# Hybrid layer step: gated linear recurrence, windowed attention and gated FFN

A Trainium2 kernel in Tile, and a series of changes to it. Each change is traced through the code, then its result is given.

The kernel runs one layer over 512 prompt tokens and 32 sample tokens, with channels on the partitions: a mixer of a gated linear recurrence and windowed attention, then a gated FFN with a short convolution. The TensorEngine multiplies float32 data that is split into high and low parts, three products per block, and most of the up-projection uses seven products of half matrices. Tiles of one tag share slots: 52 for `S`, 10 for `T`, 5 for `raw`, 2 for `pd`, and 3 and 5 PSUM banks for `psm` and `psx`. Generators and queues (`start_at`, `tick`, `later`, `result`, `slot`) decide where in the code each step between the matmuls stands. Semaphores are derived from the tile accesses, and the TensorEngine keeps the order of the code.

## The inputs

The reference program's inputs, by name, type and shape:

~~~text
x_prompt: float32 [1, 512, 1024]
x_sample: float32 [8, 4, 1024]
state_lru_h: float32 [1, 8, 1024]
state_lru_conv: float32 [1, 8, 3, 1024]
cache_win_k: float32 [1, 8, 128, 2, 128]
cache_win_v: float32 [1, 8, 128, 2, 128]
state_ffn_conv: float32 [1, 8, 2, 8192]
norm_mix_pre: float32 [1, 1024]
norm_mix_post: float32 [1, 1024]
norm_ffn_pre: float32 [1, 1024]
norm_ffn_post: float32 [1, 1024]
w_in: float32 [1, 1024, 4608]
conv_lru_w: float32 [1, 4, 1024]
conv_lru_b: float32 [1, 1024]
lru_wr: float32 [1, 8, 128, 128]
lru_br: float32 [1, 1024]
lru_wi: float32 [1, 8, 128, 128]
lru_bi: float32 [1, 1024]
lru_lambda: float32 [1, 1024]
w_lru_o: float32 [1, 1024, 1024]
w_attn_o: float32 [1, 1024, 1024]
w_out: float32 [1, 1024, 1024]
attn_sink: float32 [1, 8]
rel_bias: float32 [32, 8]
w_up: float32 [1, 1024, 8192]
ffn_conv_w: float32 [1, 3, 8192]
ffn_conv_b: float32 [1, 8192]
w_down: float32 [1, 4096, 1024]
~~~

## The kernel

This version passes the check below. Parts that the changes do not touch are left out, as marked.

~~~python
import math
from contextlib import ExitStack
import numpy as np
import concourse.bass as bass
import concourse.tile as tile
from concourse import mybir
from concourse.masks import make_identity
from concourse._compat import with_exitstack
F32 = mybir.dt.float32
F32R = mybir.dt.float32r
AF = mybir.ActivationFunctionType
ALU = mybir.AluOpType
AX = mybir.AxisListType
P = 128
D = 1024
KD = D // P
SEQ = 512
DB = 8
DT = 4
NS = DB * DT
NT = SEQ + NS
HALF = ((0, 256), (256, NT))
HALF2 = ((0, 272), (272, NT))
HN = 272
BP = SEQ - HN
NH = 8
NKV = 2
HD = 128
WIN = 128
NBK = 32
DFF = 4096
FLAT = SEQ + 7 * DB
FLATU = SEQ + 6 * DB
NEG = -1.0e30
EPS = 1e-6
SCALE = HD ** -0.5
SKEY = 2 * WIN + NKV * NS
S_BUFS = 52
W_BUFS = 12
T_BUFS = 10
RAW_BUFS = 5
SLOT = 568
CH = 4
CHAIN = 10
AHEAD = 4
LOADS = 10
DN_LOADS = 5
APART_S = 30
E_BUFS = 5
RG_APART = 0
APART = ()
DN_BUFS = 2
SUMS = (4, 3)
NORM_TICKS = (3, 1.5)
E_AHEAD = {3: 1, 4: 2, 5: 3, 6: 5, 7: 7}
YS = (0.5, 0.5)
HP = 150
NSTART = (1, 0.5)
X1_DVE = (5, 7)
YA = (0.5, 0.5)
YB = (0.5, 0.5)
EARLY = 4
PLAIN = 6
FIRST = 6
ATTN = (10, 12, 14, 16, 18, 20, 22, 24, 26, 28, 30, 32, 34, 36, 38, 40)
SAMPLE = (38, 42)
GA_TICK = 47
WARM = 7
FIRST_LATE = 55
GATES = (55, 57, 59, 61, 73, 74, 75, 76)
EXPS = (64, 64, 65, 66, 79, 79, 80, 81)
SCANS = (67, 68, 69, 71, 82, 83, 84, 85)
GL_TICK = 85
def _bucket(d):
    n = np.maximum(d, 0)
    nf = np.maximum(n, 1).astype(np.float32)
    large = 16 + (np.log(nf / np.float32(16)) / np.float32(math.log(8.0)) * np.float32(16)).astype(np.int32)
    return np.where(n < 16, n, np.minimum(large, NBK - 1))
# ... lines 79 to 112 left out
def hawk_step(ctx, tc, I, O):
    nc = tc.nc
    act, dve, pool, pe = nc.scalar, nc.vector, nc.gpsimd, nc.tensor
    keep = ctx.enter_context(tc.tile_pool(name="const", bufs=1))
    sp = ctx.enter_context(tc.tile_pool(name="slots", bufs=S_BUFS))
    wp = ctx.enter_context(tc.tile_pool(name="wsplit", bufs=W_BUFS))
    tp = ctx.enter_context(tc.tile_pool(name="temps", bufs=T_BUFS))
    rp = ctx.enter_context(tc.tile_pool(name="raw", bufs=RAW_BUFS))
    smp = ctx.enter_context(tc.tile_pool(name="small", bufs=4))
    psm = ctx.enter_context(tc.tile_pool(name="psm", bufs=3, space=bass.MemoryType.PSUM))
    psx = ctx.enter_context(tc.tile_pool(name="psx", bufs=5, space=bass.MemoryType.PSUM))
    drp = ctx.enter_context(tc.tile_pool(name="scratch", bufs=1, space=bass.MemoryType.DRAM))
    ctx.enter_context(tc.manual_schedule(engines={pe.engine}))
    mixer = ExitStack()
    cp = mixer.enter_context(tc.tile_pool(name="mixer_const", bufs=1))
    mixer.enter_context(tc.manual_schedule(engines={act.engine, dve.engine, pool.engine}))
    def S(name, dt=F32):
        return sp.tile([P, SLOT], dt, tag="s", name=name)
    def T(name, dt=F32):
        return tp.tile([P, FLAT + 4], dt, tag="t", name=name)
    def RAW(name):
        return rp.tile([P, D], F32, tag="raw", name=name)
    def PM(name):
        return psm.tile([P, 512], F32, tag="mm", name=name)
    def PX(name):
        return psx.tile([P, 512], F32, tag="aux", name=name)
    def SM(name, shape, tag="sm"):
        return smp.tile(shape, F32, tag=tag, name=name)
    def f32(ap):
        return ap.bitcast(F32)
    def mm(out, l, r, start, stop):
        pe.matmul(out, l, r, start=start, stop=stop)
    def sub(out, a, b):
        dve.tensor_tensor(out=out, in0=a, in1=b, op=ALU.subtract)
    def mul(out, a, b):
        dve.tensor_tensor(out=out, in0=a, in1=b, op=ALU.mult)
    def add(out, a, b):
        dve.tensor_tensor(out=out, in0=a, in1=b, op=ALU.add)
    def stt(out, a, s_, b, op0, op1):
        dve.scalar_tensor_tensor(out=out, in0=a, scalar=s_, in1=b, op0=op0, op1=op1)
    side, now, serial, late, last = [], [0], [0], [], []
    def start_at(t, gen):
        serial[0] += 1
        side.append([t, serial[0], gen])
    def sides():
        for e in sorted((e for e in side if e[0] <= now[0]), key=lambda e: e[:2]):
            try:
                e[0] = now[0] + (next(e[2]) or 1)
            except StopIteration:
                side.remove(e)
    def tick(target=0, dt=1):
        now[0] += dt
        todo = late[:]
        late.clear()
        split = [wsplit_hi(u) for u in wclaim(target)]
        first = (sides,) if now[0] < FIRST_LATE else ()
        for f in (*first, *todo, *((sides,) if not first else ())):
            f()
        for u in split:
            wsplit_lo(*u)
        for f in last:
            f()
        last.clear()
    def flush():
        while side or late:
            tick()
    ident = keep.tile([P, P], F32, name="ident")
    make_identity(nc, ident)
    ones = keep.tile([P, P], F32, name="ones")
    pool.memset(ones, 1.0)
    epst = keep.tile([P, 1], F32, name="epst")
# ... lines 184 to 203 left out
    def wname(i):
        return "_".join(str(z) for z in order[i])
    def wraw_parts(i, us):
        for u in us:
            nc.sync.dma_start(out=wraw[i][:, 4 * u:4 * u + 4, :], in_=wsrc(order[i])[:, 4 * u:4 * u + 4, :])
    def wload(i, halves=None):
        key = order[i]
        raw = wraw[i] = rp.tile([P, KD, P], F32, tag="raw", name="raw_" + wname(i))
# ... lines 212 to 217 left out
        else:
            nc.sync.dma_start(out=raw, in_=wsrc(key))
    def wclaim(target):
        target = min(target, 2 * len(order))
        for i in range(len(wraw), min(len(order), (target + 1) // 2 + 2)):
# ... lines 223 to 227 left out
    def wsplit_hi(un):
        i, u = un // 2, un % 2
        hl = []
        for x in "hl":
# ... lines 232 to 234 left out
            else:
                t_ = wp.tile([P, 4, P], F32R, tag="w", name=f"w{x}{u}_{wname(i)}")
# ... lines 237 to 240 left out
        return raw, hl
    def wsplit_lo(raw, hl, eng=None):
        (eng or dve).tensor_tensor(out=hl[1], in0=raw, in1=f32(hl[0]), op=ALU.subtract)
    def upto(key, a, look):
        return 2 * (wpos[key] + look) + a + 1
    class Full:
        def __init__(self, name, half=HALF):
            self.name, self.half, self.t = name, half, {}
        def alloc(self, k):
            new = S if k or self.name not in APART else (lambda nm, dt: cp.tile([P, SLOT], dt, name=nm))
            self.t[k] = (new(f"{self.name}H{k}", F32R), new(f"{self.name}L{k}", F32R))
            return self.t[k]
        def get(self, k, a, j):
            lo, hi = self.half[a]
            return self.t[k][j][:, lo:hi]
    class Pairs:
        half = HALF2
        def __init__(self, name):
            self.name, self.t = name, {}
        def get(self, k, a, j):
            if (k // 2, a) not in self.t:
                self.t[k // 2, a] = [S(f"{self.name}{x}{k // 2}_{a}", F32R) for x in "HL"]
            return self.t[k // 2, a][j][:, (k % 2) * HN:(k % 2 + 1) * HN]
    def mmhalf(ps, key, X, a, ks=range(KD), js=range(3)):
# ... lines 265 to 273 left out
        for k in ks:
# ... lines 275 to 278 left out
            mm(ps[:, :n], wl, xh, False, k == KD - 1)
    def step(key, X, a, done, target=None, look=2, quick=False):
        ps = PM("pm" + "_".join(str(z) for z in key) + f"_{a}")
        if quick:
            mmhalf(ps, key, X, a, range(4))
            now[0] += 0.5
            sides()
            mmhalf(ps, key, X, a, range(4, 8))
            done(a, ps)
        else:
            mmhalf(ps, key, X, a)
        tick(upto(key, a, look) if target is None else target, 0.5 if quick else 1)
        if not quick:
            late.append(lambda: done(a, ps))
    xp = I["x_prompt"][0]
    xs = I["x_sample"].rearrange("b t d -> (b t) d")
    TOK = [(i * P, P, xp[i * P:(i + 1) * P, :]) for i in range(4)] + [(SEQ, NS, xs)]
    rows_a = cp.tile([32, P], F32, name="rows_a")
    warm = keep.tile([P, 1], F32, name="warm")
# ... lines 298 to 306 left out
    relx = cp.tile([NBK + 1, NH], F32, name="relx")
# ... lines 308 to 330 left out
    pv = keep.tile([P, 96], F32, name="pv")
# ... lines 332 to 336 left out
    G_PRE, G_POST, G_FPRE, G_FPOST, C_W, C_B, C_BR, C_BI, C_LAM = 0, 8, 16, 24, 32, 64, 72, 80, 88
    dve.tensor_copy(pv[:, 0:8], ps0[:, 0:8])
    def newton_rstd(r, v, s_, sq):
        act.activation(s_, sq, AF.Sqrt, scale=1.0 / D, bias=epst)
        dve.tensor_scalar(v, sq, 1.0 / D, EPS, ALU.mult, ALU.add)
# ... lines 342 to 348 left out
    ss = cp.tile([P, 4, 5], F32, name="ss")
    dve.memset(ss, 1.0)
    rsc = cp.tile([P, 4], F32, name="rsc")
    dg_x = T("dg_x")
    rep = cp.tile([P, NT], F32, name="rep")
    xtd = drp.tile([KD, P, NT], F32, name="xtd")
# ... lines 355 to 364 left out
    def xtile(i, k):
        return xt[i, k // 4][:, (k % 4) * P:(k % 4 + 1) * P]
    def hsplit(k, a, ps):
        g = pv[:, G_PRE + k:G_PRE + k + 1]
        act.activation(h.get(k, a, 0), ps, AF.Copy, scale=g)
        stt(h.get(k, a, 1), ps, g, f32(h.get(k, a, 0)), ALU.mult, ALU.subtract)
    kept_x = []
    def xkeep(ks, lo, hi, src, copy):
        n = hi - lo
        t_ = S(f"xk{ks.start}_{lo}")[:, 0:n * (2 if lo == 0 else 1)]
        copy(t_, src)
        kept_x.append((xtd[ks, :, lo:hi].rearrange("k p n -> p k n"), t_.rearrange("p (k n) -> p k n", n=n)))
    def xspill():
        for o_, t_ in kept_x:
            pool.dma_start(out=o_, in_=t_)
        kept_x.clear()
# ... lines 381 to 387 left out
    def split_a(z, ks):
        for j in ks:
            hsplit(4 * z + j, 0, pta[j][:, z * 256:(z + 1) * 256])
    def keep_a(j):
        xkeep(slice(j, KD, 4), 0, 256, pta[j][:, 0:512], act.copy if j % 2 else dve.tensor_copy)
    ptb = {}
    def keep_b(k):
        xkeep(slice(k, k + 1), 256, NT, ptb.pop(k)[:, :288], act.copy if k % 2 else dve.tensor_copy)
# ... lines 396 to 430 left out
    rows_b = cp.tile([64, P], F32, name="rows_b")
    fv = keep.tile([P, 256], F32, name="fv")
    rows_f = cp.tile([P, 2, P], F32, name="rows_f")
    cc = cp.tile([P, 8], F32, name="cc")
    cneg = cp.tile([P, 8], F32, name="cneg")
    la = cp.tile([P, 8], F32, name="la")
    lz = cp.tile([P, 8], F32, name="lz")
    lz2 = cp.tile([P, 8], F32, name="lz2")
    st_rows = []
    stT = cp.tile([P, KD, 32], F32, name="stT")
# ... lines 441 to 474 left out
    sinkb = cp.tile([P, NH], F32, name="sinkb")
    sink8 = cp.tile([NH, 1], F32, name="sink8")
    hsel = cp.tile([NH, P], F32, name="hsel")
    sinkr = cp.tile([P, 1], F32, name="sinkr")
    lt = cp.tile([P, DB // 2, NH, DT], F32, name="lt")
    rel4 = cp.tile([P, NH], F32, name="rel4")
    biasS = cp.tile([P, 2, SKEY], F32, name="biasS")
    rscr = drp.tile([NH, 3 * WIN], F32, name="rscr")
    rrep = drp.tile([NH, P, 3 * WIN], F32, name="rrep")
# ... lines 484 to 538 left out
    def cache_shift():
        for src, dst in (("cache_win_k", "s_win_k"), ("cache_win_v", "s_win_v")):
            act.dma_start(out=O[dst][0, :, 0:WIN - DT, :, :].rearrange("b j k d -> b (j k d)"),
                           in_=I[src][0, :, DT:WIN, :, :].rearrange("b j k d -> b (j k d)"))
        yield
    qs = cp.tile([P, DB, NH, DT], F32, name="qs")
    kn = cp.tile([P, NKV, NS], F32, name="kn")
    vn = cp.tile([P, NKV, NS], F32, name="vn")
    Q, K, V, A = Full("q"), Full("k"), Full("v"), Full("a")
    def split_ps(X, k, a, ps):
        n = HALF[a][1] - HALF[a][0]
        act.activation(X.get(k, a, 0), ps[:, :n], AF.Copy)
        sub(X.get(k, a, 1), ps[:, :n], f32(X.get(k, a, 0)))
# ... lines 552 to 574 left out
            def scale():
                mul(t_[:, 0:NT], t_[:, 0:NT], rep)
                scaled(kv, t_)
# ... lines 578 to 596 left out
    def v_scaled(kv, v):
        pool.tensor_copy(vn[:, kv, :], v[:, SEQ:NT])
        start_at(now[0] + 1, v_tok(kv, v))
    def k_done(kv, a, ps):
        kv_done(kv, a, ps, "k", k_scaled)
    def v_done(kv, a, ps):
        kv_done(kv, a, ps, "v", v_scaled)
# ... lines 604 to 672 left out
    vnt = cp.tile([NKV * NS, HD], F32, name="vnt")
# ... lines 674 to 755 left out
    stage = cp.tile([P, KD, 36], F32, name="stage")
    L = Full("l", HALF2)
# ... lines 758 to 787 left out
    def gates(c):
# ... lines 789 to 791 left out
        rg[c] = cp.tile([P, SLOT], F32, name=f"rg{c}") if c < RG_APART else S(f"rg{c}")
# ... lines 793 to 811 left out
    def lru_exp(c):
        r = rg[c][:, 0:FLAT]
        t1 = lt_t[c] = T(f"lt{c}")[:, 0:FLAT]
        act.activation(r_t := T(f"th{c}")[:, 0:FLAT], r, AF.Tanh, scale=cc[:, c:c + 1])
        act.activation(r, r, AF.Exp, scale=cneg[:, c:c + 1])
        a2 = t1
        act.activation(a2, r, AF.Square)
        yield
        stt(t1, a2, 1.0, r_t, ALU.add, ALU.mult)
        dve.tensor_scalar(t1, t1, 0.0, None, ALU.max)
        pool.memset(t1[:, 0:1], 1.0)
    def lru_scan(c):
        r, t1, ix = rg[c], lt_t[c], xc[c]
        act.activation(t1, t1, AF.Sqrt)
        mul(ix[:, 0:FLAT], ix[:, 0:FLAT], t1)
        sep = slice(SEQ + 2, FLAT, 7)
        pool.memset(r[:, sep], 0.0)
        pool.tensor_copy(ix[:, sep], stT[:, c, 24:32])
        yield
        hs = T(f"hs{c}")
        dve.tensor_tensor_scan(hs[:, 0:FLAT], r[:, 0:FLAT], ix[:, 0:FLAT], 0.0, ALU.mult, ALU.add)
        yield
        hv = hs[:, SEQ + 3:SEQ + 3 + 7 * DB].rearrange("p (b i) -> p b i", b=DB)
        lh, ll = L.alloc(c)
        oh, ol = (x[:, SEQ:NT].rearrange("p (b t) -> p b t", b=DB) for x in (lh, ll))
        act.activation(lh[:, 0:SEQ], hs[:, 0:SEQ], AF.Copy)
        act.activation(oh, hv[:, :, 0:4], AF.Copy)
        sub(ll[:, 0:SEQ], hs[:, 0:SEQ], f32(lh[:, 0:SEQ]))
        sub(ol, hv[:, :, 0:4], f32(oh))
        pool.tensor_copy(stage[:, c, 27:28], hs[:, SEQ - 1:SEQ])
        pool.tensor_copy(stage[:, c, 28:36], hv[:, :, 3])
    def lru_states():
        o_t = rp.tile([36, D], F32, tag="raw", name="lru_rows")
# ... lines 845 to 854 left out
        yield
    def once(f, *args):
        f(*args)
        yield
# ... lines 859 to 880 left out
    def in_done(c):
        f, z = handlers[c]
        return lambda a, ps: f(z, a, ps)
# ... lines 884 to 915 left out
    sg, gl = {}, {}
    def gate_done(dst, c, name, raw):
        def f(a, ps):
            lo, hi = HALF[a]
            if a == 0:
                dst[c] = S(f"{name}{c}")
            act.activation(dst[c][:, lo:hi], ps[:, :hi - lo], AF.Copy)
            if a == 1 and not (raw and dst is gl):
                late.append(lambda: gate_scale(dst, c))
                if not raw:
                    late.append(lambda: gate_later(dst, c))
        return f
    def gate_scale(dst, c):
        mul(dst[c][:, 0:NT], dst[c][:, 0:NT], rep)
    def gate_apart(dst, c):
        gate_scale(dst, c)
        yield
        gate_later(dst, c)
    def gate_later(dst, c):
        act.activation(dst[c][:, 0:NT], dst[c][:, 0:NT], AF.Sigmoid)
    for z in mix_order:
# ... lines 937 to 942 left out
    def ao_done(c):
        def f(a, ps):
            lo, hi = HALF[a]
            mul(sg[c][:, lo:hi], sg[c][:, lo:hi], ps[:, :hi - lo])
        return f
# ... lines 948 to 960 left out
    M = Pairs("m")
    def lo_done(c):
        def f(a, ps):
            lo, hi = HALF2[a]
            g = gl[c][:, lo:hi]
            mul(g, g, ps[:, :hi - lo])
            pool.tensor_tensor(out=g, in0=g, in1=sg[c][:, lo:hi], op=ALU.add)
            def split_m():
                act.activation(M.get(c, a, 0), g, AF.Copy)
                sub(M.get(c, a, 1), g, f32(M.get(c, a, 0)))
            late.append(split_m)
        return f
# ... lines 973 to 975 left out
    mixer.close()
    def stats(acc, nch, nm, more=None):
        ps = PX("pst_" + nm)
        for z in range(nch):
            mm(ps[:, z:z + 1], acc[:, z * P:(z + 1) * P], ones[:, 0:1], z == 0, more is None and z == nch - 1)
        for z in range(nch if more is not None else 0):
            mm(ps[:, z:z + 1], more[:, z * P:(z + 1) * P], ones[:, 0:1], False, z == nch - 1)
        st = SM("nst_" + nm, [P, 3, 4], "nst")
        v, r, s_ = (st[:, z, :nch] for z in range(3))
        newton_rstd(r, v, s_, ps[:, :nch])
        return r
# ... lines 987 to 992 left out
    def spread(dg, n, nm):
        rep = PX("rep_" + nm)
        mm(rep[:, :n], ones, dg[:, :n], True, True)
        return rep
    def sq_sum(acc, src, n, first, nm):
        if first:
            act.activation(acc[:, :n], src, AF.Square)
            if n % P:
                pool.memset(acc[:, n:n + P - n % P], 0.0)
        else:
            sq = T("sq_" + nm)
            act.activation(sq[:, :n], src, AF.Square)
            add(acc[:, :n], acc[:, :n], sq[:, :n])
    fp = ctx.enter_context(tc.tile_pool(name="ffn", bufs=1))
    pd = ctx.enter_context(tc.tile_pool(name="rawdn", bufs=DN_BUFS))
    trans = ExitStack()
    npool = trans.enter_context(tc.tile_pool(name="norm2", bufs=1))
    parts = {}
    def part_pool(which):
        if not parts:
            trans.close()
            parts["e"] = ctx.enter_context(tc.tile_pool(name="parts", bufs=E_BUFS))
            parts["p"] = ctx.enter_context(tc.tile_pool(name="psums", bufs=2))
        return parts[which]
    def EP(name):
        return part_pool("e").tile([P, HN], F32, tag="e", name=name)
    B = {}
    def operand(nm, k, j):
        if (nm, k // 2) not in B:
            B[nm, k // 2] = [S(f"{nm}{x}{k // 2}", F32R) for x in "HL"]
        return B[nm, k // 2][j][:, (k % 2) * HN:(k % 2 + 1) * HN]
    def operand2(nm, k2, j):
        operand(nm, 2 * k2, j)
        return B[nm, k2][j][:, 0:2 * HN]
    def split_operand(nm, k2, src):
        act.activation(operand2(nm, k2, 0), src, AF.Copy)
        sub(operand2(nm, k2, 1), src, f32(operand2(nm, k2, 0)))
    h2f, mt = {}, [S(f"mt{c}") for c in range(8)]
    x1d = drp.tile([KD, P, NT], F32, name="x1d")
    def h2_half0(c):
        if c // 2 not in h2f:
            h2f[c // 2] = S(f"h2f{c // 2}")
        return h2f[c // 2][:, (c % 2) * HN:(c % 2 + 1) * HN]
    def norm_chain(a, acc):
# ... lines 1037 to 1044 left out
        with tc.high_priority(offset=HP):
            rep = spread(dg, n, f"m{a}")
            acc2 = T(f"accx{a}")
            sq = {}
            def x1_(c):
                return x1[c][:, lo:hi]
            for c in range(0 if a else 8):
                m_ = mt[c][:, lo:hi]
                stt(m_, m_, pv[:, G_POST + c:G_POST + c + 1], rep[:, :n], ALU.mult, ALU.mult)
                pool.tensor_tensor(out=x1_(c), in0=x1_(c), in1=m_, op=ALU.add)
                sq_sum(acc2, x1_(c), n, c == 0, f"x{a}_{c}")
            def sum_up(c):
                add(acc2[:, :n], acc2[:, :n], sq[c][:, :n])
            for g in range(5 if a else 0):
                for c in range(2 * g, 2 * g + 2) if g < 4 else ():
                    m_ = mt[c][:, lo:hi]
                    stt(m_, m_, pv[:, G_POST + c:G_POST + c + 1], rep[:, :n], ALU.mult, ALU.mult)
                    if c not in X1_DVE:
                        pool.tensor_tensor(out=x1_(c), in0=x1_(c), in1=m_, op=ALU.add)
                    else:
                        add(x1_(c), x1_(c), m_)
                for c in range(2 * g - 2, 2 * g) if g else ():
                    sq[c] = acc2 if c == 0 else T(f"sq_x{a}_{c}")
                    act.activation(sq[c][:, :n], x1_(c), AF.Square)
                    if c == 0 and n % P:
                        pool.memset(acc2[:, n:n + P - n % P], 0.0)
                for c in {2: (1,), 3: (2, 3, 4, 5), 4: (6, 7)}.get(g, ()):
                    sum_up(c)
                if g < 4:
                    yield 0.5
        yield NORM_TICKS[a]
        with tc.high_priority(offset=HP):
            r = stats(acc2, nch, f"f{a}")
            yield YS[a]
            dg = diag(r, n, f"f{a}")
        yield YB[a]
        with tc.high_priority(offset=HP):
            rep = spread(dg, n, f"f{a}")
            def normed(c, dst):
                stt(dst, x1[c][:, lo:hi], pv[:, G_FPRE + c:G_FPRE + c + 1], rep[:, :n], ALU.mult, ALU.mult)
            def first(k2):
                return h2f[k2][:, 0:2 * HN]
# ... lines 1087 to 1093 left out
            def second(k2):
                return n2[k2]
            def high(nm, src):
                for k in range(2):
                    act.activation(operand2(nm, k, 0), src(k), AF.Copy)
            def low(nm, src):
                for k in range(2):
                    sub(operand2(nm, k, 1), src(k), f32(operand2(nm, k, 0)))
            for k2 in range(5):
                if k2 < 4:
                    n2[k2] = npool.tile([P, 2 * HN], F32, name=f"h2t{k2}")
# ... lines 1105 to 1129 left out
            for nm, src in (("t3", second), ("t1", first), ("t4", lambda k: first(2 + k))):
# ... lines 1131 to 1133 left out
                yield 0.5
    def out_done(c, acc):
        def f(a, ps):
            lo, hi = HALF2[a]
            n = hi - lo
            if (a, c) != (1, 7):
                act.activation(mt[c][:, lo:hi], ps[:, :n], AF.Copy)
                sq_sum(acc, mt[c][:, lo:hi], n, c == 0, f"wo{a}_{c}")
                return
            with tc.high_priority(offset=4 * HP):
                sq_sum(acc, ps[:, :n], n, False, f"wo{a}_{c}")
                act.activation(mt[c][:, lo:hi], ps[:, :n], AF.Copy)
        return f
    QL = 32 // CH - 1
    XOF = {"a11": "b11", "a12": "b21", "p2": "t2", "p3": "t3", "p1": "t1", "p4": "b22", "a22": "t4"}
    early = [j for p_ in range(EARLY) for j in (p_, 32 + p_)]
    plan, due = [], 0
    ready = {p_: 4 * (p_ - EARLY) + CHAIN + 6 for p_ in range(EARLY)}
    halves_ = [("dn", q, c, a) for q in range(QL) for c in range(8) for a in range(2)]
    for p_ in range(EARLY, 32):
        if p_ < PLAIN:
            todo_ = [("q", j, u, a) for j in (p_, 32 + p_) for u in range(2) for a in range(2)]
            places = [x for x in todo_ if x[2] == x[3] == 1]
        else:
            todo_ = [("s", p_, nm) for nm in XOF]
            places = [x for x in todo_ if x[2] in (("p1", "a22") if p_ > 32 - CH else ("a12", "p3", "p1", "a22"))]
        for x in todo_:
            plan.append(x)
            ready[p_] = len(plan) + CHAIN + 3
            due += x in places
            while due and halves_ and len(plan) >= ready.get(CH * halves_[0][1] + CH - 1, len(plan) + 1):
                plan.append(halves_.pop(0))
                due -= 1
    plan += halves_
    apart = {x[1] for x, y in zip(plan, plan[1:]) if x[0] == "s" and x[2] == "p1" and y[0] == "s"}
    units = [("e", early[z + y], u) for z in range(0, len(early), 2) for u in range(2) for y in range(2)]
    nearly = len(units)
    units += [x[:3] for x in plan if x[0] == "s" or x[3] == 0] + [("dn", QL, c) for c in range(8)]
    raws, usplit, used = {}, {}, [0, 0, 0, 0]
    def needs(key):
        if key[0] in "eq":
            return [("up", key[1], "")]
        if key[0] == "dn":
            return [key]
        _, p_, nm = key
        return {"a11": [("up", p_, "")], "a12": [("up", p_, "")], "p2": [("up", 32 + p_, ""), ("up", p_, "s")],
                "p3": [], "p1": [], "p4": [], "a22": []}[nm]
    def load(key):
        if key in raws:
            return
        nm = "raw_" + "_".join(str(z) for z in key)
        if key[0] == "dn" and key[1] == QL:
            c = key[2] // 2 * 2
            both = rp.tile([P, CH, 2 * P], F32, tag="raw", name=nm)
            nc.sync.dma_start(out=both, in_=w_dn[QL * CH * P:, c * P:(c + 2) * P].rearrange("(k p) n -> p k n", p=P))
            for z in range(2):
                raws["dn", QL, c + z] = both[:, :, z * P:(z + 1) * P]
            return
        if key[2] == "s" and key[1] >= APART_S:
            raws[key] = [S(f"{nm}{z}")[:, 0:512].rearrange("p (k n) -> p k n", k=4) for z in range(2)]
            src = w_up[:, key[1] * P:(key[1] + 1) * P].rearrange("(z k p) n -> z p k n", z=2, p=P)
            for z in range(2):
                nc.sync.dma_start(out=raws[key][z], in_=src[z])
            return
        if key[0] == "dn":
            _, q, c = key
            raws[key] = raw = pd.tile([P, CH, P], F32, tag="d", name=nm)
            src = w_dn[q * CH * P:(q + 1) * CH * P, c * P:(c + 1) * P]
        else:
            raws[key] = raw = rp.tile([P, KD, P], F32, tag="raw", name=nm)
            src = w_up[:, key[1] * P:(key[1] + 1) * P]
        nc.sync.dma_start(out=raw, in_=src.rearrange("(k p) n -> p k n", p=P))
    def source(key):
        if key[0] in "eq":
            return raws["up", key[1], ""][:, 4 * key[2]:4 * key[2] + 4, :]
        if key[0] == "dn":
            return raws[key]
        _, p_, nm = key
        if nm == "p3":
            return raws["p3", p_]
        r = raws["up", 32 + p_ if nm in ("p1", "a22") else p_, "s" if nm in ("p2", "p4") else ""]
        if isinstance(r, list):
            return r[nm == "p4"]
        return r[:, 0:4, :] if nm in ("a11", "p1", "p2") else r[:, 4:8, :]
    def sums(p_, part):
        w = {nm: source(("s", p_, nm)) for nm in ("p1", "p2", "p4", "a22")}
        if part == 0:
            raws["p3", p_] = part_pool("p").tile([P, 4, P], F32, tag="p", name=f"p3_{p_}")
            add(raws["p3", p_], w["p2"], w["p1"])
        else:
            add(w["p1"], w["p1"], w["a22"])
            pool.dma_start(out=w["p2"], in_=w["p1"], accum_op=ALU.add)
            pool.dma_start(out=w["p4"], in_=w["p2"], accum_op=ALU.add)
    def do_high(key):
        src, hl = source(key), []
        for x in "hl":
# ... lines 1230 to 1232 left out
            else:
                t_ = wp.tile([P, 4, P], F32R, tag="w", name=nm)
# ... lines 1235 to 1237 left out
    def do_low(key):
        hl, src = usplit[key]
        sub(hl[1], src, f32(hl[0]))
        usplit[key] = hl
    sumq = sorted((i - SUMS[part], key[1], part) for i, key in enumerate(units) for part in range(2)
                  if key[0] == "s" and key[2] == "p2")
    def ahead(n, lag=1):
        def upto_(z, m, f):
            while used[z] < min(m, len(units)):
                f(units[used[z]])
                used[z] += 1
        upto_(3, n + DN_LOADS, lambda key: [load(r) for r in needs(key) if key[0] == "dn"])
        upto_(0, n + LOADS, lambda key: [load(r) for r in needs(key) if key[0] != "dn"])
        while used[2] < min(n, len(units)):
            m = used[2] + 1
            upto_(2, m, do_high)
            upto_(1, m - lag, do_low)
        upto_(1, n - lag, do_low)
        while sumq and sumq[0][0] <= n + 1:
            sums(*sumq.pop(0)[1:])
    at = [0]
    def consumed(k=1, lag=1, limit=10 ** 6):
        at[0] += k
        ahead(min(at[0] + AHEAD, limit), lag)
    sfT = fp.tile([P, KD, 16, 8], F32, name="sfT")
    stage_p = fp.tile([P, KD, 2, 8], F32, name="stage_p")
    sf_rows = []
    def ffn_prev():
        for kk in range(2):
            px = PX(f"psf{kk}")
            for j in range(4):
                k = 4 * kk + j
                pe.transpose(px[:, j * P:(j + 1) * P], sf_rows[0][:, k * P:(k + 1) * P], ident)
            act.copy(sfT[:, 4 * kk:4 * kk + 4].rearrange("p c r m -> p c (r m)"),
                     px.rearrange("p (c x) -> p c x", c=4))
    for a in range(2):
        acc = T(f"acc{a}")
        for c in range(8):
            step(("out", c), M, a, out_done(c, acc), target=upto(("out", c), 1, 3), quick=True)
            if (a, c) == (0, 2):
                sf_rows.append(RAW("sf_rows"))
                nc.sync.dma_start(out=sf_rows[0], in_=I["state_ffn_conv"].rearrange("o b i (m n) -> (o b i m) n", n=D))
            if (a, c) == (0, 6):
                ffn_prev()
            if a == 1 and c >= 3:
                ahead(E_AHEAD[c], 0)
        start_at(now[0] + NSTART[a], norm_chain(a, acc))
    def round_(dt=0.5):
        tick(0, dt)
    def product(ps, ws, nm, start, stop):
        for k in range(4):
            wh, wl = (ws[j][:, k, :] for j in range(2))
            xh, xl = operand(nm, k, 0), operand(nm, k, 1)
            for i, (w, x) in enumerate(((wh, xh), (wh, xl), (wl, xh))):
                pe.matmul(ps[:, :HN], w, x, start=start and k == 0 and i == 0, stop=stop and k == 3 and i == 2,
                          skip_group_check=True)
    ut = {}
    def utile(j):
        ut[j] = u = T(f"u{j}")
        dve.memset(u[:, 0:2], 0.0)
        return u
    def samples(u):
        return u[:, SEQ + 2:SEQ + 2 + 6 * DB].rearrange("p (b i) -> p b i", b=DB)
    def halves2(u, x):
        return ((u[:, 2 + HN:2 + SEQ], x[:, 0:BP]),
                (samples(u)[:, :, 2:6], x[:, BP:HN].rearrange("p (b t) -> p b t", b=DB)))
    def states(j):
        m, c = j // 8, j % 8
        uv = samples(ut[j])
        sv = sfT[:, c, :, m].rearrange("p (b i) -> p b i", b=DB)
        act.copy(uv[:, :, 0:2], sv)
        act.copy(sv, uv[:, :, 4:6])
        act.copy(stage_p[:, c, :, m], ut[j][:, SEQ:SEQ + 2])
    def tap(j, t):
        u = ut[j]
        if t == 0:
# ... lines 1314 to 1319 left out
    F = Full("f")
    def glu(p_, stage_):
        yv, yg = yt[p_], yt[32 + p_]
        if stage_ == 0:
# ... lines 1324 to 1335 left out
    turn, todo = [0], {}
    def later(k, f, *args):
        todo.setdefault(turn[0] + k, []).append(lambda: f(*args))
    def result(f, *args):
        todo.setdefault(turn[0] + 1, []).insert(0, lambda: f(*args))
    def slot(k=1, lag=1, limit=10 ** 6):
        for f in todo.pop(turn[0], []):
            f()
        if k:
            consumed(k, lag, limit)
        turn[0] += 1
        round_()
# ... lines 1348 to 1353 left out
    def plain_done(j, a, ps):
        p_ = j % 32
        if a == 0:
            if j in early:
                act.copy(kept(j), ps[:, :HN])
            else:
                act.copy(utile(j)[:, 2:2 + HN], ps[:, :HN])
            return
        if j in early:
            act.copy(utile(j)[:, 2:2 + HN], kept(j))
        for o in halves2(ut[j], ps):
            act.copy(*o)
        states(j)
        chain = [(1, tap, j, 0), (2, tap, j, 1), (3, tap, j, 2)]
        if j >= 32:
            chain += [(4, glu, p_, 0), (5, glu, p_, 1), (6, glu, p_, 2), (7, glu, p_, 3)]
        for k, f, *args in chain:
            later(k, f, *args)
    def plain(kind, j, u, a):
        if u == 0:
            qps[j, a] = PX(f"pq{a}_{j}")
        product(qps[j, a], usplit[kind, j, u], (("b11", "b12"), ("b21", "b22"))[u][a], u == 0, u == 1)
        if u == 1:
            result(plain_done, j, a, qps[j, a])
    pst, e_ = {}, {}
    def pair(p_, nm):
        jv, jg = p_, 32 + p_
        ps, e = pst.setdefault(p_, {}), e_.setdefault(p_, {})
        bank = {"a11": "x", "a12": "z", "p2": "x", "p3": "y", "p1": "x", "p4": "w" if p_ in apart else "x",
                "a22": "y"}[nm]
        start = bank not in ps
# ... lines 1385 to 1388 left out
        def taken(nm_):
            e[nm_] = EP(f"{nm_}_{p_}")
            act.copy(e[nm_], z)
# ... lines 1392 to 1396 left out
        def c11():
            add(utile(jv)[:, 2:2 + HN], e["e1"], z)
# ... lines 1399 to 1406 left out
        def c21():
            sub(ut[jg][:, 2:2 + HN], z, e["u2"])
            states(jv)
        if nm in ("a11", "a12", "p2", "p1", "p4", "a22"):
            f = {"a11": lambda: taken("e1"), "a12": c11, "p2": lambda: taken("u2"), "p1": u4_c22, "p4": c12, "a22": c21}[nm]
            result(f)
        if nm == "a22":
            for k, f, *args in ((1, tap, jv, 0), (2, tap, jv, 1), (2, tap, jg, 0), (3, tap, jv, 2), (4, tap, jg, 1),
                                (5, tap, jg, 2), (6, glu, p_, 0), (7, glu, p_, 1), (8, glu, p_, 2), (9, glu, p_, 3)):
                later(k + 3 if k >= 8 and p_ % CH == CH - 1 and p_ < 31 else k, f, *args)
    ft, xtok = {}, {}
    def down(q, c, a, done, mid=None):
        lo, hi = HALF[a]
        ps = PM(f"pmdn_{q}_{c}_{a}")
        for k in range(CH):
            if k == CH // 2 and mid is not None:
                mid()
            wh, wl = (usplit["dn", q, c][j][:, k, :] for j in range(2))
            xh, xl = (F.get(q * CH + k, a, j) for j in range(2))
            mm(ps[:, :hi - lo], wh, xh, k == 0, False)
            mm(ps[:, :hi - lo], wh, xl, False, False)
            mm(ps[:, :hi - lo], wl, xh, False, k == CH - 1)
        result(done, a, ps)
    def down_done(q, c):
        def f(a, ps):
            lo, hi = HALF[a]
            if q == 0:
                if a == 0:
                    ft[c] = S(f"ft{c}")
                act.activation(ft[c][:, lo:hi], ps[:, :hi - lo], AF.Copy)
            else:
                add(ft[c][:, lo:hi], ft[c][:, lo:hi], ps[:, :hi - lo])
        return f
# ... lines 1440 to 1478 left out
    for j in early:
        for u in range(2):
            plain("e", j, u, 1)
            s_ += 1
            slot(s_ <= AHEAD, int(s_ < AHEAD))
    for i, x in enumerate(plan):
        if x[0] == "s":
            pair(*x[1:])
            slot()
        elif x[0] == "q":
            plain(*x)
            slot(x[3])
        else:
            _, q, c, a = x
            down(q, c, a, down_done(q, c))
            slot(a)
        if x in (("s", 31, "a12"), ("s", 31, "a22")):
            for c in range(0, 4) if x[2] == "a12" else range(4, 8):
                load(("dn", QL, c))
        if i == len(plan) - 8:
            start_at(now[0] + 1, x1_again())
            start_at(now[0] + 3, ffn_states())
    yp, ys = O["y_p"][0], O["y_s"].rearrange("b t d -> (b t) d")
    acc3, sq3 = [T(f"acc3{a}") for a in range(2)], [{}, {}]
    lo1, n1 = HALF[1][0], HALF[1][1] - HALF[1][0]
    def last_done(c):
        def f(a, ps):
            lo, hi = HALF[a]
            n = hi - lo
            f_ = ft[c][:, lo:hi]
            add(f_, f_, ps[:, :n])
            if c >= 2:
                add(acc3[a][:, :n], acc3[a][:, :n], sq3[a][c - 1][:, :n])
            sq3[a][c] = acc3[a] if c == 0 else T(f"sq_ft{a}_{c}")
            act.activation(sq3[a][c][:, :n], f_, AF.Square)
            if c == 0 and n % P:
                pool.memset(sq3[a][c][:, n:n + P - n % P], 0.0)
            if a == 0:
                act.activation(f_, f_, AF.Copy, scale=pv[:, G_FPOST + c:G_FPOST + c + 1])
            elif c == 7:
                add(acc3[1][:, :n], acc3[1][:, :n], sq3[1][7][:, :n])
        return f
    def last_sums(a, nch, ps):
        ts = (acc3[1],) if a else (acc3[0], sq3[0][7])
        for j, t_ in enumerate(ts):
            for z in range(nch):
                mm(ps[:, z:z + 1], t_[:, z * P:(z + 1) * P], ones[:, 0:1], j == 0 and z == 0,
                   j == len(ts) - 1 and z == nch - 1)
        st = SM(f"nst_o{a}", [P, 3, 4], "nst")
        v, r, s_ = (st[:, z, :nch] for z in range(3))
        act.activation(s_, ps[:, :nch], AF.Sqrt, scale=1.0 / D, bias=epst)
        return v, r, s_, ps[:, :nch]
    def last_newton(v, r, s_, sq):
        dve.tensor_scalar(v, sq, 1.0 / D, EPS, ALU.mult, ALU.add)
        dve.reciprocal(r, s_)
        mul(s_, r, r)
        stt(s_, s_, -0.5, v, ALU.mult, ALU.mult)
        stt(r, s_, 1.5, r, ALU.add, ALU.mult)
        return r
    fin = {}
    def b_sums():
        fin["b"] = last_sums(1, 3, PX("pst_o1"))
    def b_scale():
        fin["dg"] = diag(last_newton(*fin["b"]), n1, "o1")
    def b_spread():
        fin["rep"] = spread(fin["dg"], n1, "o1")
    def b_norm(c):
        f_ = ft[c][:, lo1:lo1 + n1]
        stt(f_, f_, pv[:, G_FPOST + c:G_FPOST + c + 1], fin["rep"][:, :n1], ALU.mult, ALU.mult)
        pool.tensor_tensor(out=f_, in0=f_, in1=x1r[c][:, lo1:lo1 + n1], op=ALU.add)
    def rows(i, kk, bank):
        t0, nn, _ = TOK[i]
        px = fin[i, kk] = bank(f"pyo{i}_{kk}")
        for j in range(4):
            pe.transpose(px[:nn, j * P:(j + 1) * P], ft[4 * kk + j][:, t0:t0 + nn], ident)
    def b_out(i, kk, copy=act.copy):
        t0, nn, _ = TOK[i]
        o = S(f"yo{i}_{kk}")[:nn, 0:512]
        copy(o, fin[i, kk][:nn, :])
        if i < 4:
            nc.sync.dma_start(out=yp[t0:t0 + nn, kk * 512:(kk + 1) * 512], in_=o)
        else:
            fin["o", kk] = o
    def a_out(i, kk, r):
        o = xtok[i, kk][:, 0:512]
        if (i, kk) == (1, 1):
            t_ = S("yo_a")[:, 0:512]
            act.activation(t_, fin[i, kk], AF.Copy, scale=r[:, i:i + 1])
            pool.tensor_tensor(out=o, in0=o, in1=t_, op=ALU.add)
        else:
            stt(o, fin[i, kk], r[:, i:i + 1], o, ALU.mult, ALU.add)
        nc.sync.dma_start(out=yp[i * P:(i + 1) * P, kk * 512:kk * 512 + 512], in_=o)
    for a in (1, 0):
        for c in range(8):
            down(QL, c, a, last_done(c), b_sums if (a, c) == (0, 1) else None)
            if a == 0:
                for k, f, *args in {0: ((1, b_scale),),
                                    2: ((0, b_spread), *((1, b_norm, c_) for c_ in range(4))),
                                    4: ((1, b_norm, 4), (1, b_norm, 5)), 5: ((1, b_norm, 6), (1, b_norm, 7),
                                        (0, rows, 2, 0, PX), (0, rows, 3, 0, PX), (1, b_out, 2, 0), (1, b_out, 3, 0))
                                    }.get(c, ()):
                    later(k, f, *args)
            slot()
    for i in (2, 3):
        rows(i, 1, PX)
    while todo:
        slot(0)
    b_out(2, 1, dve.tensor_copy)
    fin["a"] = last_sums(0, 2, PM("pst_o0"))
    b_out(3, 1)
    rows(0, 0, PM)
    r = last_newton(*fin["a"])
    rows(1, 1, PX)
    rows(1, 0, PM)
    a_out(0, 0, r)
    rows(0, 1, PX)
    a_out(1, 0, r)
    a_out(1, 1, r)
    for kk in range(2):
        rows(4, kk, PX)
    for kk in range(2):
        b_out(4, kk)
    a_out(0, 1, r)
    for kk in range(2):
        act.dma_start(out=ys[:, kk * 512:(kk + 1) * 512], in_=fin["o", kk])
    order_.close()
_INS = ["x_prompt", "x_sample", "state_lru_h", "state_lru_conv", "cache_win_k", "cache_win_v", "state_ffn_conv",
        "norm_mix_pre", "norm_mix_post", "norm_ffn_pre", "norm_ffn_post", "w_in", "conv_lru_w", "conv_lru_b",
        "lru_wr", "lru_br", "lru_wi", "lru_bi", "lru_lambda", "w_lru_o", "w_attn_o", "w_out", "attn_sink",
        "rel_bias", "w_up", "ffn_conv_w", "ffn_conv_b", "w_down"]
_OUTS = [("y_p", (1, 512, 1024)), ("y_s", (8, 4, 1024)), ("p_lru_h", (1, 1, 1024)), ("p_lru_conv", (1, 1, 3, 1024)),
         ("p_win_k", (1, 1, 128, 2, 128)), ("p_win_v", (1, 1, 128, 2, 128)), ("p_ffn_conv", (1, 1, 2, 8192)),
         ("s_lru_h", (1, 8, 1024)), ("s_lru_conv", (1, 8, 3, 1024)), ("s_win_k", (1, 8, 128, 2, 128)),
         ("s_win_v", (1, 8, 128, 2, 128)), ("s_ffn_conv", (1, 8, 2, 8192))]
def kernel(**inputs):
# ... lines 1614 to 1617 left out
    for name in _INS:
        a = np.ascontiguousarray(inputs[name])
        arrays[f"in_{name}_dram"] = a
        I[name] = nc.dram_tensor(f"in_{name}_dram", a.shape, mybir.dt.from_np(a.dtype), kind="ExternalInput").ap()
    for name, a in _shape_constants().items():
        arrays[f"in_{name}_dram"] = a
        I[name] = nc.dram_tensor(f"in_{name}_dram", a.shape, mybir.dt.from_np(a.dtype), kind="ExternalInput").ap()
    for i, (name, shape) in enumerate(_OUTS):
        O[name] = nc.dram_tensor(f"out_{i}_dram", shape, F32, kind="ExternalOutput").ap()
# ... lines 1627 to 1631 left out
~~~

## The check

Each version is built for the chip and then run in the instruction-level simulator with its race detector on. The run must end, and the outputs must be finite and agree with the reference within bounds. A version can fail by a data race (a PSUM bank conflict among them), a semaphore race, a deadlock, NaN or inf, wrong values, a read of memory that it has not written, or a refusal by the build. The simulator fills memory that was never written with NaN and refuses most reads of bytes that still belong to an earlier tile. Tile gives a tile its slot at its first write; tiles of one tag take their slots in the order in which the code first writes them, while other ready work may be reordered; a deadlock over slots is found when the kernel is built.

## Change 1, to the kernel above

~~~diff
--- before.py
+++ after.py
@@ -1415,12 +1415,10 @@
                                 (5, tap, jg, 2), (6, glu, p_, 0), (7, glu, p_, 1), (8, glu, p_, 2), (9, glu, p_, 3)):
                 later(k + 3 if k >= 8 and p_ % CH == CH - 1 and p_ < 31 else k, f, *args)
     ft, xtok = {}, {}
-    def down(q, c, a, done, mid=None):
+    def down(q, c, a, done):
         lo, hi = HALF[a]
         ps = PM(f"pmdn_{q}_{c}_{a}")
         for k in range(CH):
-            if k == CH // 2 and mid is not None:
-                mid()
             wh, wl = (usplit["dn", q, c][j][:, k, :] for j in range(2))
             xh, xl = (F.get(q * CH + k, a, j) for j in range(2))
             mm(ps[:, :hi - lo], wh, xh, k == 0, False)
@@ -1511,19 +1509,15 @@
                 add(acc3[a][:, :n], acc3[a][:, :n], sq3[a][c - 1][:, :n])
             sq3[a][c] = acc3[a] if c == 0 else T(f"sq_ft{a}_{c}")
             act.activation(sq3[a][c][:, :n], f_, AF.Square)
-            if c == 0 and n % P:
+            if c in (0, 7) and n % P:
                 pool.memset(sq3[a][c][:, n:n + P - n % P], 0.0)
             if a == 0:
                 act.activation(f_, f_, AF.Copy, scale=pv[:, G_FPOST + c:G_FPOST + c + 1])
-            elif c == 7:
-                add(acc3[1][:, :n], acc3[1][:, :n], sq3[1][7][:, :n])
         return f
     def last_sums(a, nch, ps):
-        ts = (acc3[1],) if a else (acc3[0], sq3[0][7])
-        for j, t_ in enumerate(ts):
+        for j, t_ in enumerate((acc3[a], sq3[a][7])):
             for z in range(nch):
-                mm(ps[:, z:z + 1], t_[:, z * P:(z + 1) * P], ones[:, 0:1], j == 0 and z == 0,
-                   j == len(ts) - 1 and z == nch - 1)
+                mm(ps[:, z:z + 1], t_[:, z * P:(z + 1) * P], ones[:, 0:1], j == 0 and z == 0, j == 1 and z == nch - 1)
         st = SM(f"nst_o{a}", [P, 3, 4], "nst")
         v, r, s_ = (st[:, z, :nch] for z in range(3))
         act.activation(s_, ps[:, :nch], AF.Sqrt, scale=1.0 / D, bias=epst)
@@ -1551,15 +1545,13 @@
         px = fin[i, kk] = bank(f"pyo{i}_{kk}")
         for j in range(4):
             pe.transpose(px[:nn, j * P:(j + 1) * P], ft[4 * kk + j][:, t0:t0 + nn], ident)
-    def b_out(i, kk, copy=act.copy):
+    def b_out(i, kk):
         t0, nn, _ = TOK[i]
+        dst = yp[t0:t0 + nn, :] if i < 4 else ys
         o = S(f"yo{i}_{kk}")[:nn, 0:512]
-        copy(o, fin[i, kk][:nn, :])
-        if i < 4:
-            nc.sync.dma_start(out=yp[t0:t0 + nn, kk * 512:(kk + 1) * 512], in_=o)
-        else:
-            fin["o", kk] = o
-    def a_out(i, kk, r):
+        act.copy(o, fin[i, kk][:nn, :])
+        nc.sync.dma_start(out=dst[:, kk * 512:(kk + 1) * 512], in_=o)
+    def a_out(i, kk, r, eng):
         o = xtok[i, kk][:, 0:512]
         if (i, kk) == (1, 1):
             t_ = S("yo_a")[:, 0:512]
@@ -1567,40 +1559,38 @@
             pool.tensor_tensor(out=o, in0=o, in1=t_, op=ALU.add)
         else:
             stt(o, fin[i, kk], r[:, i:i + 1], o, ALU.mult, ALU.add)
-        nc.sync.dma_start(out=yp[i * P:(i + 1) * P, kk * 512:kk * 512 + 512], in_=o)
+        eng.dma_start(out=yp[i * P:(i + 1) * P, kk * 512:kk * 512 + 512], in_=o)
     for a in (1, 0):
         for c in range(8):
-            down(QL, c, a, last_done(c), b_sums if (a, c) == (0, 1) else None)
+            down(QL, c, a, last_done(c))
             if a == 0:
-                for k, f, *args in {0: ((1, b_scale),),
-                                    2: ((0, b_spread), *((1, b_norm, c_) for c_ in range(4))),
-                                    4: ((1, b_norm, 4), (1, b_norm, 5)), 5: ((1, b_norm, 6), (1, b_norm, 7),
-                                        (0, rows, 2, 0, PX), (0, rows, 3, 0, PX), (1, b_out, 2, 0), (1, b_out, 3, 0))
+                for k, f, *args in {0: ((0, b_sums), (1, b_scale)), 2: ((0, b_spread), (1, b_norm, 0), (1, b_norm, 1)),
+                                    3: ((1, b_norm, 2), (1, b_norm, 3)), 4: ((1, b_norm, 4), (1, b_norm, 5)),
+                                    5: ((1, b_norm, 6), (1, b_norm, 7)),
+                                    6: ((0, rows, 2, 0, PX), (0, rows, 3, 0, PX), (1, b_out, 2, 0), (1, b_out, 3, 0))
                                     }.get(c, ()):
                     later(k, f, *args)
             slot()
+    rows(4, 0, PX)
+    rows(0, 0, PM)
+    while todo:
+        slot(0)
+    b_out(4, 0)
+    fin["a"] = last_sums(0, 2, PM("pst_o0"))
     for i in (2, 3):
         rows(i, 1, PX)
-    while todo:
-        slot(0)
-    b_out(2, 1, dve.tensor_copy)
-    fin["a"] = last_sums(0, 2, PM("pst_o0"))
+    r = last_newton(*fin["a"])
+    rows(1, 0, PM)
+    b_out(2, 1)
+    for i in (0, 1):
+        rows(i, 1, PX)
     b_out(3, 1)
-    rows(0, 0, PM)
-    r = last_newton(*fin["a"])
-    rows(1, 1, PX)
-    rows(1, 0, PM)
-    a_out(0, 0, r)
-    rows(0, 1, PX)
-    a_out(1, 0, r)
-    a_out(1, 1, r)
-    for kk in range(2):
-        rows(4, kk, PX)
-    for kk in range(2):
-        b_out(4, kk)
-    a_out(0, 1, r)
-    for kk in range(2):
-        act.dma_start(out=ys[:, kk * 512:(kk + 1) * 512], in_=fin["o", kk])
+    a_out(0, 0, r, act)
+    a_out(1, 1, r, nc.sync)
+    a_out(1, 0, r, act)
+    rows(4, 1, PX)
+    b_out(4, 1)
+    a_out(0, 1, r, nc.sync)
     order_.close()
 _INS = ["x_prompt", "x_sample", "state_lru_h", "state_lru_conv", "cache_win_k", "cache_win_v", "state_ffn_conv",
         "norm_mix_pre", "norm_mix_post", "norm_ffn_pre", "norm_ffn_post", "w_in", "conv_lru_w", "conv_lru_b",
~~~

The change has `last_sums` add `acc3[a]` and `sq3[a][7]` on the TensorEngine for both halves, drops `mid` from `down`, and reorders the closing `rows`, `b_out` and `a_out` calls. Two things are to be checked: whether every column of `sq3[1][7]` that `b_sums` reads has been written by then, and whether the `psm` and `psx` slots free in the new order of first writes.

`HALF[1]` gives `n` = 288, and `last_sums(1, 3, ...)` reads columns 0 to 383 of both tiles. The `Square` writes 0 to 287, and `if c in (0, 7) and n % P` zeroes 288 to 383 of `acc3[1]` and of `sq3[1][7]`. Half 0 has 256 columns and two blocks, so no tail. `result` puts `last_done` of (1, 7) at the head of the turn to which `later(0, b_sums)` appends, so both writes precede the matmuls. `acc3[1]` then holds squares 0 to 6 and the eighth enters once. The one start clears the whole bank's bits, as the Trainium skill's PSUM page says, so columns 1 and 2 overwrite first and the second tile adds.

In `psx`, `pst_o1`, `rep_o1` and the `rows` tiles (2, 0), (3, 0), (4, 0) take five slots. The tiles (2, 1), (3, 1), (0, 1), (1, 1), (4, 1) follow `b_scale`, `b_norm(7)`, `b_out(2, 0)`, `b_out(3, 0)` and `b_out(4, 0)`. In `psm`, (0, 0), `pst_o0` and (1, 0) follow `last_done` of (0, 5), (0, 6), (0, 7). Each release stands earlier in the code than the write that needs it.

Verdict: it passes the check.

Result: the version passed the check.

## Change 2, to the kernel above

~~~diff
--- before.py
+++ after.py
@@ -46,12 +46,13 @@
 LOADS = 10
 DN_LOADS = 5
 APART_S = 30
+PLACES = (("a12", "p3", "p1", "a22"), ("a12", "p3", "p1"), ("a12", "p3", "p1"), ("a12",))
 E_BUFS = 5
 RG_APART = 0
 APART = ()
 DN_BUFS = 2
 SUMS = (4, 3)
-NORM_TICKS = (3, 1.5)
+NORM_TICKS = (3, 1)
 E_AHEAD = {3: 1, 4: 2, 5: 3, 6: 5, 7: 7}
 YS = (0.5, 0.5)
 HP = 150
@@ -1063,14 +1064,13 @@
                         pool.tensor_tensor(out=x1_(c), in0=x1_(c), in1=m_, op=ALU.add)
                     else:
                         add(x1_(c), x1_(c), m_)
-                for c in range(2 * g - 2, 2 * g) if g else ():
-                    sq[c] = acc2 if c == 0 else T(f"sq_x{a}_{c}")
-                    act.activation(sq[c][:, :n], x1_(c), AF.Square)
-                    if c == 0 and n % P:
-                        pool.memset(acc2[:, n:n + P - n % P], 0.0)
-                for c in {2: (1,), 3: (2, 3, 4, 5), 4: (6, 7)}.get(g, ()):
-                    sum_up(c)
-                if g < 4:
+                if 0 < g < 5:
+                    sq[g - 1] = T(f"sq_x{a}_{g - 1}")[:, 0:2 * n]
+                    for z in range(2):
+                        act.activation(sq[g - 1][:, z * n:(z + 1) * n], x1_(2 * g - 2 + z), AF.Square)
+                if g > 2:
+                    sum_up(g - 2)
+                if g < 5:
                     yield 0.5
         yield NORM_TICKS[a]
         with tc.high_priority(offset=HP):
@@ -1156,7 +1156,7 @@
             places = [x for x in todo_ if x[2] == x[3] == 1]
         else:
             todo_ = [("s", p_, nm) for nm in XOF]
-            places = [x for x in todo_ if x[2] in (("p1", "a22") if p_ > 32 - CH else ("a12", "p3", "p1", "a22"))]
+            places = [x for x in todo_ if x[2] in PLACES[max(0, p_ - 28)]]
         for x in todo_:
             plan.append(x)
             ready[p_] = len(plan) + CHAIN + 3
@@ -1178,7 +1178,7 @@
         _, p_, nm = key
         return {"a11": [("up", p_, "")], "a12": [("up", p_, "")], "p2": [("up", 32 + p_, ""), ("up", p_, "s")],
                 "p3": [], "p1": [], "p4": [], "a22": []}[nm]
-    def load(key):
+    def load(key, eng=nc.sync):
         if key in raws:
             return
         nm = "raw_" + "_".join(str(z) for z in key)
@@ -1193,11 +1193,12 @@
             raws[key] = [S(f"{nm}{z}")[:, 0:512].rearrange("p (k n) -> p k n", k=4) for z in range(2)]
             src = w_up[:, key[1] * P:(key[1] + 1) * P].rearrange("(z k p) n -> z p k n", z=2, p=P)
             for z in range(2):
-                nc.sync.dma_start(out=raws[key][z], in_=src[z])
+                eng.dma_start(out=raws[key][z], in_=src[z])
             return
         if key[0] == "dn":
             _, q, c = key
-            raws[key] = raw = pd.tile([P, CH, P], F32, tag="d", name=nm)
+            raws[key] = raw = (S(nm)[:, 0:512].rearrange("p (k n) -> p k n", k=CH) if q == QL - 1 and c > 4 else
+                               pd.tile([P, CH, P], F32, tag="d", name=nm))
             src = w_dn[q * CH * P:(q + 1) * CH * P, c * P:(c + 1) * P]
         else:
             raws[key] = raw = rp.tile([P, KD, P], F32, tag="raw", name=nm)
@@ -1492,6 +1493,8 @@
             _, q, c, a = x
             down(q, c, a, down_done(q, c))
             slot(a)
+        if x == ("s", APART_S - 2, "p3"):
+            load(("up", APART_S, "s"), act)
         if x in (("s", 31, "a12"), ("s", 31, "a22")):
             for c in range(0, 4) if x[2] == "a12" else range(4, 8):
                 load(("dn", QL, c))
~~~

The change squares two channels into each `sq` tile in `norm_chain`, regroups `sum_up`, sets the down-projection `places` by `PLACES`, and moves some weight loads to `S` tiles and the `act` queue. Two things are to be checked: whether `acc2` of half 1 is written before it is read and gathers all eight squares, and whether the added `S` tiles find slots in first-write order.

For half 1, `acc2 = T(f"accx{a}")` only declares the tile. The removed lines made it the tile of the first square and zeroed its tail; the new lines square only into `T(f"sq_x{a}_{g - 1}")`. `sum_up` stays `add(acc2[:, :n], acc2[:, :n], sq[c][:, :n])`. Steps 0 to 2 leave `acc2` alone, so `sum_up(1)` at g = 3 is its first access, and it reads the columns it is about to write. The ten slots of tag "t" have already held the `sq_sum` tiles of the output loop, so those bytes belong to an earlier tile and the read is refused. A second fault lies behind it: `range(5 if a else 0)` runs only `sum_up(1)` and `sum_up(2)` over `:n`, so channels 2 and 4 alone are added. That would show later, in values.

The added `S` tiles are the three loads with `q == QL - 1 and c > 4`. `ahead` places them nine units early, from `("s", 31, "a11")` on. There six operand names hold 24 tiles, `ft` 8, F of 24 to 29 12, and one "s" pair 2; the first load makes 47 of 52. These loads stand far behind the step that fails.

Verdict: it reads memory that it has not written, or goes out of bounds.

Result: the version read memory that it had not written, or went out of bounds.

~~~text
RuntimeError: Attempt to read data for sbuf tensor accx1_5989 (id: 735) accessed memory that's potentially conflicting with
  - sq_wo1_4_5767 (line 133, id: 700)
~~~

## Change 3, to the kernel above

~~~diff
--- before.py
+++ after.py
@@ -46,12 +46,13 @@
 LOADS = 10
 DN_LOADS = 5
 APART_S = 30
+PLACES = (("a12", "p3", "p1", "a22"), ("a12", "p3", "p1"), ("a12", "p3", "p1"), ("a12",))
 E_BUFS = 5
 RG_APART = 0
 APART = ()
 DN_BUFS = 2
 SUMS = (4, 3)
-NORM_TICKS = (3, 1.5)
+NORM_TICKS = (3, 1)
 E_AHEAD = {3: 1, 4: 2, 5: 3, 6: 5, 7: 7}
 YS = (0.5, 0.5)
 HP = 150
@@ -1053,9 +1054,13 @@
                 stt(m_, m_, pv[:, G_POST + c:G_POST + c + 1], rep[:, :n], ALU.mult, ALU.mult)
                 pool.tensor_tensor(out=x1_(c), in0=x1_(c), in1=m_, op=ALU.add)
                 sq_sum(acc2, x1_(c), n, c == 0, f"x{a}_{c}")
-            def sum_up(c):
-                add(acc2[:, :n], acc2[:, :n], sq[c][:, :n])
-            for g in range(5 if a else 0):
+            def sum_up(k):
+                add(sq[0], sq[0], sq[k])
+                if k == 3:
+                    add(acc2[:, :n], sq[0][:, 0:n], sq[0][:, n:2 * n])
+            if a and n % P:
+                pool.memset(acc2[:, n:n + P - n % P], 0.0)
+            for g in range(6 if a else 0):
                 for c in range(2 * g, 2 * g + 2) if g < 4 else ():
                     m_ = mt[c][:, lo:hi]
                     stt(m_, m_, pv[:, G_POST + c:G_POST + c + 1], rep[:, :n], ALU.mult, ALU.mult)
@@ -1063,14 +1068,13 @@
                         pool.tensor_tensor(out=x1_(c), in0=x1_(c), in1=m_, op=ALU.add)
                     else:
                         add(x1_(c), x1_(c), m_)
-                for c in range(2 * g - 2, 2 * g) if g else ():
-                    sq[c] = acc2 if c == 0 else T(f"sq_x{a}_{c}")
-                    act.activation(sq[c][:, :n], x1_(c), AF.Square)
-                    if c == 0 and n % P:
-                        pool.memset(acc2[:, n:n + P - n % P], 0.0)
-                for c in {2: (1,), 3: (2, 3, 4, 5), 4: (6, 7)}.get(g, ()):
-                    sum_up(c)
-                if g < 4:
+                if 0 < g < 5:
+                    sq[g - 1] = T(f"sq_x{a}_{g - 1}")[:, 0:2 * n]
+                    for z in range(2):
+                        act.activation(sq[g - 1][:, z * n:(z + 1) * n], x1_(2 * g - 2 + z), AF.Square)
+                if g > 2:
+                    sum_up(g - 2)
+                if g < 5:
                     yield 0.5
         yield NORM_TICKS[a]
         with tc.high_priority(offset=HP):
@@ -1156,7 +1160,7 @@
             places = [x for x in todo_ if x[2] == x[3] == 1]
         else:
             todo_ = [("s", p_, nm) for nm in XOF]
-            places = [x for x in todo_ if x[2] in (("p1", "a22") if p_ > 32 - CH else ("a12", "p3", "p1", "a22"))]
+            places = [x for x in todo_ if x[2] in PLACES[max(0, p_ - 28)]]
         for x in todo_:
             plan.append(x)
             ready[p_] = len(plan) + CHAIN + 3
@@ -1178,7 +1182,7 @@
         _, p_, nm = key
         return {"a11": [("up", p_, "")], "a12": [("up", p_, "")], "p2": [("up", 32 + p_, ""), ("up", p_, "s")],
                 "p3": [], "p1": [], "p4": [], "a22": []}[nm]
-    def load(key):
+    def load(key, eng=nc.sync):
         if key in raws:
             return
         nm = "raw_" + "_".join(str(z) for z in key)
@@ -1193,11 +1197,12 @@
             raws[key] = [S(f"{nm}{z}")[:, 0:512].rearrange("p (k n) -> p k n", k=4) for z in range(2)]
             src = w_up[:, key[1] * P:(key[1] + 1) * P].rearrange("(z k p) n -> z p k n", z=2, p=P)
             for z in range(2):
-                nc.sync.dma_start(out=raws[key][z], in_=src[z])
+                eng.dma_start(out=raws[key][z], in_=src[z])
             return
         if key[0] == "dn":
             _, q, c = key
-            raws[key] = raw = pd.tile([P, CH, P], F32, tag="d", name=nm)
+            raws[key] = raw = (S(nm)[:, 0:512].rearrange("p (k n) -> p k n", k=CH) if q == QL - 1 and c > 4 else
+                               pd.tile([P, CH, P], F32, tag="d", name=nm))
             src = w_dn[q * CH * P:(q + 1) * CH * P, c * P:(c + 1) * P]
         else:
             raws[key] = raw = rp.tile([P, KD, P], F32, tag="raw", name=nm)
@@ -1492,6 +1497,8 @@
             _, q, c, a = x
             down(q, c, a, down_done(q, c))
             slot(a)
+        if x == ("s", APART_S - 2, "p3"):
+            load(("up", APART_S, "s"), act)
         if x in (("s", 31, "a12"), ("s", 31, "a22")):
             for c in range(0, 4) if x[2] == "a12" else range(4, 8):
                 load(("dn", QL, c))
~~~

The change squares channel pairs into `sq` tiles, sums them in `sq[0]` and folds that into `acc2`, sets `places` by `PLACES`, and loads some weights earlier or into `S` tiles. Two things are to be checked: whether `acc2` holds all eight squares and a zeroed tail before `stats` reads it, and whether the added `S` tiles get slots in first-write order without a cycle.

`if a and n % P` zeroes the tail of `acc2` before the first step. Step g updates channels 2g and 2g + 1, and the next step squares them into the two halves of one `sq` tile, 544 of its 572 columns. `range(6 if a else 0)` runs `sum_up(1)`, `sum_up(2)`, `sum_up(3)` at steps 3, 4 and 5, each behind its square. `sq[0]` thus gathers four pairs, and `k == 3` writes the sum of both halves to `acc2[:, :n]` before `stats`. Five yields of 0.5 and a wait of 1 make 3.5 ticks, as four and 1.5 did, so the operands keep their place.

Seven operand names hold 28 `S` tiles and `ft` 8. At `("s", 28, "p3")` F of 20 to 26 holds 14, and the `act` pair makes 52 of 52. The `glu` stages that write F of 27 stand 11 and 12 turns behind its "a22"; the first waits until `("dn", 5, 7, 1)`, one turn later, has last read F of 20 to 23, and those matmuls need nothing behind that write. The first of the three `dn` tiles loads behind `("s", 31, "a11")`: 24 + 8 + 12 + 2 + 1 = 47. The other two follow "a12" and "p2", each of which frees four more.

Verdict: it passes the check.

Result: the version passed the check.

## Change 4, to the kernel above

~~~diff
--- before.py
+++ after.py
@@ -1189,12 +1189,6 @@
             for z in range(2):
                 raws["dn", QL, c + z] = both[:, :, z * P:(z + 1) * P]
             return
-        if key[2] == "s" and key[1] >= APART_S:
-            raws[key] = [S(f"{nm}{z}")[:, 0:512].rearrange("p (k n) -> p k n", k=4) for z in range(2)]
-            src = w_up[:, key[1] * P:(key[1] + 1) * P].rearrange("(z k p) n -> z p k n", z=2, p=P)
-            for z in range(2):
-                nc.sync.dma_start(out=raws[key][z], in_=src[z])
-            return
         if key[0] == "dn":
             _, q, c = key
             raws[key] = raw = pd.tile([P, CH, P], F32, tag="d", name=nm)
@@ -1212,8 +1206,6 @@
         if nm == "p3":
             return raws["p3", p_]
         r = raws["up", 32 + p_ if nm in ("p1", "a22") else p_, "s" if nm in ("p2", "p4") else ""]
-        if isinstance(r, list):
-            return r[nm == "p4"]
         return r[:, 0:4, :] if nm in ("a11", "p1", "p2") else r[:, 4:8, :]
     def sums(p_, part):
         w = {nm: source(("s", p_, nm)) for nm in ("p1", "p2", "p4", "a22")}
@@ -1246,8 +1238,7 @@
             while used[z] < min(m, len(units)):
                 f(units[used[z]])
                 used[z] += 1
-        upto_(3, n + DN_LOADS, lambda key: [load(r) for r in needs(key) if key[0] == "dn"])
-        upto_(0, n + LOADS, lambda key: [load(r) for r in needs(key) if key[0] != "dn"])
+        upto_(0, n + LOADS, lambda key: [load(r) for r in needs(key)])
         while used[2] < min(n, len(units)):
             m = used[2] + 1
             upto_(2, m, do_high)
~~~

The change loads every `"s"` copy of `w_up` into the `raw` pool instead of `S` tiles from `APART_S` on, and issues down-projection loads `LOADS` units ahead with the others. Two things are to be checked: whether the `DN_BUFS` slots of `pd` free without waiting on loads queued behind them, and whether the five `raw` slots suffice for the last `w_up` and `QL` tiles.

A `dn` tile of `pd` is read only by its own split, `do_high` and `do_low`. `upto_(0, n + LOADS, ...)` issues every load on `nc.sync` in the order of `units`. For `p_` 7 to 28, nine units hold two `dn`, so a load at unit m needs the slot of unit m - 9, whose `do_low` stands two `ahead` calls later. Even if the queue held there, that split reads a tile queued earlier, and the `sums` in front of it serve units up to m - 3. At the end c = 3 to 7 follow one another, each waiting for the split of c - 2. Behind those loads `ahead` issues only `dn` tiles, because `("up", 63, "")` and `("up", 31, "s")` are queued before. Every wait is for a lower unit, so no circle forms.

The last `raw` tiles that `load` takes are the three of `p_` 31 and four `QL` pairs. Before the first pair's load both splits of `("up", 31, "")` have been issued. At the third pair the two tiles holding "p1", "a22", "p2" and "p4" remain with three pairs, five of five. Before the fourth pair both of those have been split, which leaves four.

Verdict: it passes the check.

Result: the version passed the check.
